# A change to a kernel

A Trainium2 kernel in Tile. Each change is traced through the code before it is run; then its result is given, and at the end why.

## The inputs

From the reference program:

~~~python
D_MODEL = 1024
BATCH = 1
SEQ = 1024
DEPTH = 1
DEC_BATCH = 8
DEC_SEQ = 16
PAST_LEN = 1024
CHUNK = 64
HEAD_DIM = 64
N_HEADS = D_MODEL // HEAD_DIM
N_HEADS_SB = N_HEADS // 2
N_HEADS_CB = N_HEADS - N_HEADS_SB
W_SB = N_HEADS_SB * HEAD_DIM
W_CB = N_HEADS_CB * HEAD_DIM
MIX_WIDTH = W_SB + W_CB
BAND_CHUNKS = 8
BAND = BAND_CHUNKS * CHUNK
REL_MAX = 128
D_FF = -(-8 * D_MODEL // (3 * 256)) * 256
PLE_DIM = 256
QBLOCK = 128
EPS = 1e-6
kernel_name = "hymba_stickbreak_chunkband_stream_step"
_drawn_inputs = setup_inputs
def setup_inputs(seed: int = 0) -> dict:
    key = jax.random.key(seed)
    ks = jax.random.split(key, 24)
    n = jax.random.normal
    f = jnp.float32
    lb = min(BAND, PAST_LEN)
    return {
        "x_prompt": n(ks[0], (BATCH, SEQ, D_MODEL), f),
        "x_sample": n(ks[1], (DEC_BATCH, DEC_SEQ, D_MODEL), f),
        "p_prompt": n(ks[2], (DEPTH, BATCH, SEQ, PLE_DIM), f),
        "p_sample": n(ks[3], (DEPTH, DEC_BATCH, DEC_SEQ, PLE_DIM), f),
        "cache_sb_k": n(ks[4], (DEPTH, DEC_BATCH, PAST_LEN, N_HEADS_SB, HEAD_DIM), f),
        "cache_sb_v": n(ks[5], (DEPTH, DEC_BATCH, PAST_LEN, N_HEADS_SB, HEAD_DIM), f),
        "cache_cb_k": n(ks[6], (DEPTH, DEC_BATCH, lb, N_HEADS_CB, HEAD_DIM), f),
        "cache_cb_v": n(ks[7], (DEPTH, DEC_BATCH, lb, N_HEADS_CB, HEAD_DIM), f),
        "g_mix": 1.0 + 0.05 * n(ks[8], (DEPTH, D_MODEL), f),
        "w_in": n(ks[9], (DEPTH, D_MODEL, 3 * MIX_WIDTH), f) * D_MODEL ** -0.5,
        "rel_table": 0.5 * n(ks[10], (DEPTH, 2 * REL_MAX + 1, N_HEADS_CB), f),
        "g_out_sb": 1.0 + 0.05 * n(ks[11], (DEPTH, W_SB), f),
        "g_out_cb": 1.0 + 0.05 * n(ks[12], (DEPTH, W_CB), f),
        "w_out": n(ks[13], (DEPTH, MIX_WIDTH, D_MODEL), f) * MIX_WIDTH ** -0.5,
        "g_ffn": 1.0 + 0.05 * n(ks[14], (DEPTH, D_MODEL), f),
        "w_gate": n(ks[15], (DEPTH, D_MODEL, D_FF), f) * D_MODEL ** -0.5,
        "w_up": n(ks[16], (DEPTH, D_MODEL, D_FF), f) * D_MODEL ** -0.5,
        "w_down": n(ks[17], (DEPTH, D_FF, D_MODEL), f) * D_FF ** -0.5,
        "g_ple": 1.0 + 0.05 * n(ks[18], (DEPTH, D_MODEL), f),
        "w_ple_gate": n(ks[19], (DEPTH, D_MODEL, D_MODEL), f) * D_MODEL ** -0.5,
        "w_ple_proj": n(ks[20], (DEPTH, PLE_DIM, D_MODEL), f) * PLE_DIM ** -0.5,
        "g_final": 1.0 + 0.05 * n(ks[21], (D_MODEL,), f),
    }
def setup_inputs(seed=0):
    import zlib
    import numpy as np
    out = dict(_drawn_inputs(seed))
    spreads = {}
    factors = {'g_ple': 21.545}
    for name, (base, spread) in spreads.items():
        noise = np.random.default_rng([zlib.crc32(name.encode()), seed]).standard_normal(out[name].shape)
        drawn = base * np.exp(spread * noise) if base else spread * noise
        out[name] = __import__('jax').numpy.asarray(drawn.astype(out[name].dtype))
    for name, factor in factors.items():
        out[name] = (out[name] * factor).astype(out[name].dtype)
    return out
~~~

## The kernel

This version passes the check below.

~~~python
from contextlib import ExitStack
from itertools import zip_longest
import numpy as np
import concourse.bacc as _bacc
import concourse.bass as bass
import concourse.tile as tile
from concourse import mybir
from concourse._compat import with_exitstack
from concourse.bass_utils import run_bass_kernel_spmd as _run
from concourse.masks import make_identity
F32 = mybir.dt.float32
F32R = mybir.dt.float32r
BF16 = mybir.dt.bfloat16
AF = mybir.ActivationFunctionType
ALU = mybir.AluOpType
AX = mybir.AxisListType
PSUM = bass.MemoryType.PSUM
DRAM = bass.MemoryType.DRAM
P = 128
D = 1024
KT = 8
NP = 8
NT = 9
HD = 64
DFF = 2816
EPS = 1e-6
NEG = -1e30
def interleave(main, side, ratio):
    due = 0.0
    for _ in main:
        due += ratio
        while due >= 1.0:
            due -= 1.0
            if next(side, "end") == "end":
                due = float("-inf")
    for _ in side:
        pass
@with_exitstack
def tile_hymba_step(
    ctx: ExitStack,
    tc: tile.TileContext,
    x_prompt: bass.AP,
    x_sample: bass.AP,
    p_prompt: bass.AP,
    p_sample: bass.AP,
    cache_sb_k: bass.AP,
    cache_sb_v: bass.AP,
    cache_cb_k: bass.AP,
    cache_cb_v: bass.AP,
    g_mix: bass.AP,
    w_in: bass.AP,
    rel: bass.AP,
    rel_new: bass.AP,
    g_out_sb: bass.AP,
    g_out_cb: bass.AP,
    w_out: bass.AP,
    g_ffn: bass.AP,
    w_gate: bass.AP,
    w_up: bass.AP,
    w_down: bass.AP,
    g_ple: bass.AP,
    w_ple_gate: bass.AP,
    w_ple_proj: bass.AP,
    g_final: bass.AP,
    consts: bass.AP,
    y_prompt: bass.AP,
    y_sample: bass.AP,
    sb_k_p: bass.AP,
    sb_v_p: bass.AP,
    cb_k_p: bass.AP,
    cb_v_p: bass.AP,
    sb_k_s: bass.AP,
    sb_v_s: bass.AP,
    cb_k_s: bass.AP,
    cb_v_s: bass.AP,
):
    nc = tc.nc
    V, A, G, T = nc.vector, nc.scalar, nc.gpsimd, nc.tensor
    cst = ctx.enter_context(tc.tile_pool(name="cst", bufs=1))
    dram = ctx.enter_context(tc.tile_pool(name="dram", bufs=1, space=DRAM))
    ident = cst.tile([P, P], F32, name="ident")
    make_identity(nc, ident)
    identb = cst.tile([P, P], BF16, name="identb")
    V.tensor_copy(identb, ident)
    maskb = cst.tile([P, P], BF16, name="maskb")
    G.memset(maskb, 0.0)
    G.affine_select(out=maskb, in_=maskb, pattern=[[-1, P]], compare_op=ALU.is_ge, fill=NEG, base=-1,
                    channel_multiplier=1)
    nhalf = cst.tile([P, 16], F32, name="nhalf")
    V.memset(nhalf, -0.5)
    twice = cst.tile([P, HD], F32, name="twice")
    V.tensor_copy(twice[0:HD], ident[0:HD, 0:HD])
    V.tensor_copy(twice[HD:P], ident[HD:P, HD:P])
    g_out = cst.tile([P, KT], F32, name="g_out")
    zero = cst.tile([P, P], F32, name="zero")
    V.memset(zero, 0.0)
    x_tok = [x_prompt[0, t * P : (t + 1) * P, :] for t in range(NP)] + [x_sample.rearrange("b i d -> (b i) d")]
    p_tok = [p_prompt[0, 0, t * P : (t + 1) * P, :] for t in range(NP)] + [
        p_sample[0].rearrange("b i d -> (b i) d")
    ]
    y_tok = [y_prompt[0, t * P : (t + 1) * P, :] for t in range(NP)] + [y_sample.rearrange("b i d -> (b i) d")]
    def mm3(out, ah, al, bh, bl, start, stop):
        T.matmul(out, lhsT=ah, rhs=bh, start=start, stop=False)
        T.matmul(out, lhsT=ah, rhs=bl, start=False, stop=False)
        T.matmul(out, lhsT=al, rhs=bh, start=False, stop=stop)
    def sub(eng, out, a, hi):
        eng.tensor_tensor(out, a, hi.bitcast(F32), op=ALU.subtract)
    def rstd_of(pool, ss, n, scale, tag):
        r = pool.tile([P, n], F32, name="r_" + tag, tag="r_" + tag)
        V.tensor_scalar(r[:, :n], ss, scale, EPS, op0=ALU.mult, op1=ALU.add)
        G.tensor_tensor(r[:, :n], r[:, :n], nhalf[:, :n], op=ALU.pow)
        return r
    def load_row(pool, src, tag):
        t_ = pool.tile([P, D], F32, name="row_" + tag, tag=tag)
        nc.sync.dma_start(t_, src.broadcast_to([P, D]))
        return t_
    class Chunks:
        def __init__(self, pool, pre, width, raws, pairs):
            self.pool, self.pre, self.width, self.raws, self.pairs = pool, pre, width, raws, pairs
        def raw(self, src, k, n):
            r = self.pool.tile([P, self.width], F32, name=self.pre + "raw", tag=self.pre + "raw", bufs=self.raws)
            v = r[:, : k * n].rearrange("p (k n) -> p k n", k=k)
            nc.sync.dma_start(v, src)
            return v
        def pair(self, k, n):
            out = []
            for part in ("hi", "lo"):
                t_ = self.pool.tile([P, self.width], F32R, name=self.pre + part, tag=self.pre + part, bufs=self.pairs)
                out.append(t_[:, : k * n].rearrange("p (k n) -> p k n", k=k))
            return out
        def parts(self, v, k, n, cuts, eng=None):
            h, l = self.pair(k, n)
            s = k // cuts
            for i in range(cuts):
                o = slice(i * s, (i + 1) * s)
                A.copy(h[:, o], v[:, o])
                sub(eng or G, l[:, o], v[:, o], h[:, o])
            return h, l
        def load(self, src, k, n, cuts=2):
            return self.parts(self.raw(src, k, n), k, n, cuts)
    def cols(w, c, n=256):
        return w[:, c * n : (c + 1) * n].rearrange("(k p) c -> p k c", p=P)
    class Transposed:
        def __init__(self):
            self.t = [[[None, None] for g in range(3)] for n in "hl"]
        def add(self, pool, half, name):
            for n in range(2):
                for g in range(3):
                    self.t[n][g][half] = pool.tile([P, KT // 2, 384], F32R, name=f"{name}{'hl'[n]}{g}{half}")
        def rows(self, g, k):
            return [self.t[n][g][k // 4][:, k % 4] for n in range(2)]
        def tok(self, t, k):
            g, o = divmod(t, 3)
            return [v[:, o * P : (o + 1) * P] for v in self.rows(g, k)]
        def dst(self, t, half):
            g, o = divmod(t, 3)
            return [self.t[n][g][half][:, :, o * P : (o + 1) * P] for n in range(2)]
    def transposed(pst, h, hT, t):
        for half in range(2):
            dh, dl = hT.dst(t, half)
            pt = pst.tile([P, 512], F32, name="pt", tag="T")
            for j in range(4):
                c = (half * 4 + j) * P
                T.transpose(pt[:, j * P : (j + 1) * P], h[:, c : c + P], ident)
            pv = pt.rearrange("p (k n) -> p k n", k=4)
            A.copy(dh, pv)
            sub(V, dl, pv, dh)
    def normed(pool, x, g_row, t, bufs=2):
        h = pool.tile([P, D], F32, name="hrow", tag="hrow", bufs=bufs)
        ss = pool.tile([P, 1], F32, name="ss", tag="ss")
        A.activation(h, x, AF.Square, accum_out=ss)
        r = rstd_of(pool, ss, 1, 1.0 / D, "n")
        V.scalar_tensor_tensor(h, x, r[:, 0:1], g_row, op0=ALU.mult, op1=ALU.mult)
        return h
    qkT = [[[dram.tile([4, P, NT * P], F32, name=f"{nm}T{g}{n}") for n in "hl"] for nm in "qk"] for g in range(2)]
    vhl = [dram.tile([2, NT * P, 512], F32, name=f"v{g}") for g in range(2)]
    mixp = [dram.tile([NP * P, P], F32, name=f"mixp{i}") for i in range(8)]
    proj = dram.tile([NT * P, D], F32, name="proj")
    mixs = [dram.tile([8 * P, HD], F32, name=f"mixs{i}") for i in range(2)]
    kv_prompt = {(0, 1): sb_k_p, (0, 2): sb_v_p, (1, 1): cb_k_p, (1, 2): cb_v_p}
    kv_sample = {(0, 1): sb_k_s, (0, 2): sb_v_s, (1, 1): cb_k_s, (1, 2): cb_v_s}
    def qkv_group(grp, ch, hT, stg, pso, pst):
        def parts(n, src, scale=1.0):
            hl = [stg.tile([P, 384], F32R, name=f"st{x}", tag=f"st{x}")[:, :n] for x in "hl"]
            if scale == 1.0:
                A.copy(hl[0], src)
                sub(V, hl[1], src, hl[0])
            else:
                A.activation(hl[0], src, AF.Copy, scale=scale)
                V.scalar_tensor_tensor(hl[1], src, scale, hl[0].bitcast(F32), op0=ALU.mult, op1=ALU.subtract)
            return [x.bitcast(F32) for x in hl]
        def transposed_out(w, c, g, hl):
            for x in range(2):
                nc.sync.dma_start(qkT[grp][w][x][c, :, g * 384 : (g + 1) * 384], hl[x])
        order = [(w, c) for w in (0, 1, 2) for c in range(2)]
        for i, (w, c) in enumerate(order):
                if i == 0:
                    nxt = ch.load(cols(w_in[0], (grp * 3 + w) * 2 + c), KT, 256, 4)
                wh, wl = nxt
                if i + 1 < len(order):
                    w2, c2 = order[i + 1]
                    nxt = ch.load(cols(w_in[0], (grp * 3 + w2) * 2 + c2), KT, 256, 2)
                if w == 0:
                    for pr in range(2):
                        m = slice(pr * P, (pr + 1) * P)
                        for g in range(3):
                            ps = pso.tile([P, 384], F32, name="ps", tag="O")
                            for k in range(KT):
                                mm3(ps, wh[:, k, m], wl[:, k, m], *hT.rows(g, k), k == 0, k == KT - 1)
                            transposed_out(0, c * 2 + pr, g, parts(384, ps, HD**-0.5))
                            yield
                    continue
                for g in range(3):
                    st = stg.tile([P, 3, 256], F32, name="st", tag="st", bufs=2)
                    for o in range(3):
                        ps = pso.tile([P, 256], F32, name="ps", tag="O")
                        for k in range(KT):
                            mm3(ps, *hT.tok(g * 3 + o, k), wh[:, k], wl[:, k], k == 0, k == KT - 1)
                        (V.tensor_copy if o % 2 else A.copy)(st[:, o], ps)
                        if o < 2:
                            yield
                    if w == 1:
                        for pr in range(2):
                            pt = pst.tile([P, 384], F32, name="pt", tag="T")
                            for o in range(3):
                                T.transpose(pt[:, o * P : (o + 1) * P], st[:, o, pr * P : (pr + 1) * P], ident)
                            transposed_out(1, c * 2 + pr, g, parts(384, pt))
                    else:
                        sv = stg.tile([P, 12, 2, HD], F32R, name="sv", tag="sv", bufs=1)
                        flat = st.rearrange("p t (h d) -> p (t h) d", d=HD)
                        A.copy(sv[:, :, 0, :], flat)
                        sub(G, sv[:, :, 1, :], flat, sv[:, :, 0, :])
                        nc.sync.dma_start(
                            vhl[grp][c, g * 384 : (g + 1) * 384, :].rearrange("(t p) n -> p t n", p=P),
                            sv.bitcast(F32).rearrange("p (t h) x d -> p t (h x d)", t=3),
                        )
                    first = 4 if grp else 0
                    ts_ = [t for t in range(g * 3, g * 3 + 3) if first <= t < NP]
                    if ts_:
                        lo, hi = ts_[0], ts_[-1] + 1
                        nc.sync.dma_start(
                            kv_prompt[grp, w][0, 0, (lo - first) * P : (hi - first) * P, c * 4 : c * 4 + 4, :]
                            .rearrange("(t p) h d -> p t (h d)", p=P),
                            st[:, lo - g * 3 : hi - g * 3],
                        )
                    if g == 2:
                        nc.sync.dma_start(
                            kv_sample[grp, w][0, :, :, c * 4 : c * 4 + 4, :].rearrange("b i h d -> (b i) (h d)"),
                            st[:, 2],
                        )
                    yield
    def decode(ch, dk):
        sel = dk.tile([P, 2, P], F32, name="sel")
        nc.sync.dma_start(sel, consts[:, 0:256].rearrange("p (a b) -> p a b", a=2))
        causal = dk.tile([P, 16], F32, name="causal")
        nc.sync.dma_start(causal, consts[:, 256:272])
        bias = dk.tile([P, 528], F32, name="bias")
        nc.sync.dma_start(bias, rel_new)
        new = {}
        def sample(grp, what):
            if what == "v":
                t_ = dk.tile([P, 2, 4, 2, HD], F32R, name="sv")
                nc.sync.dma_start(t_.bitcast(F32).rearrange("p c h x d -> p c (h x d)"),
                                  vhl[grp][:, NP * P :, :].rearrange("c p n -> p c n"))
                new[grp, what] = [t_[:, :, :, x, :] for x in range(2)]
                return
            for x in range(2):
                t_ = dk.tile([P, 4, P], F32R, name=f"s{what}{x}", tag=f"s{what}{x}")
                nc.sync.dma_start(t_.bitcast(F32), qkT[grp]["qk".index(what)][x][:, :, NP * P :].rearrange("c p n -> p c n"))
                new.setdefault((grp, what), []).append(t_)
        for what in "qk":
            sample(0, what)
        qbd = []
        for i in range(2):
            pair = [dk.tile([P, 4, P], F32R, name=f"qbd{i}{j}") for j in range(2)]
            for t_ in pair:
                G.tensor_copy(t_, zero.unsqueeze(1).broadcast_to([P, 4, P]))
            qbd.append(pair)
        yield
        nkc = [4, 2]
        batch = [{"grp": grp, "b": b} for grp in range(2) for b in range(8)]
        seq = []
        for n in range(17):
            ks = [("k", n, c) for c in range(nkc[batch[n]["grp"]])] if n < 16 else []
            vs = [("v", n - 1, c) for c in range(nkc[batch[n - 1]["grp"]])] if n else []
            for pieces in zip_longest(ks, vs):
                seq += [x for x in pieces if x]
        raws, split = {}, {}
        def fetch(i):
            kind, n, c = seq[i]
            grp, b = batch[n]["grp"], batch[n]["b"]
            src = ((cache_sb_k, cache_cb_k) if kind == "k" else (cache_sb_v, cache_cb_v))[grp]
            src = src[0, b, c * 256 : (c + 1) * 256]
            raws[i] = ch.raw(src.rearrange("(n p) h d -> p n (h d)", p=P), 2, 512)
        def prepare(i):
            kind, n, c = seq[i]
            st, raw = batch[n], raws.pop(i)
            grp, b = st["grp"], st["b"]
            last = c == nkc[grp] - 1
            if kind == "v":
                h, l = ch.parts(raw, 2, 512, 1)
                own = [st["wn"]] if last else []
                split[i] = h, l, flip([st["w"][:, n * P : (n + 1) * P] for n in (2 * c, 2 * c + 1)] + own)
                return
            if c == 0:
                qT = new[grp, "q"]
                q = st["q"] = qbd[n % 2]
                for part in range(2):
                    for half in range(2):
                        s = slice(half * 64, half * 64 + 64)
                        flat = q[part].rearrange("p a b -> p (a b)")[s]
                        dst = bass.AP(
                            tensor=flat.tensor,
                            offset=flat[:, half * 16 : half * 16 + 1].offset,
                            ap=[flat.ap[0], [160, 4], [1, 16]],
                        )
                        G.tensor_copy(dst, qT[part][s, :, b * 16 : b * 16 + 16].bitcast(F32))
                st["w"] = dk.tile([P, nkc[grp] * 256 + 16], F32, name="wdec", tag="w", bufs=2)
                st["mx"] = None
            nk = 272 if last else 256
            kh, kl = ch.pair(4, nk)
            for m in range(2):
                pt = ps["d"].tile([P, 512], F32, name="pt", tag="T")
                for pr in range(4):
                    T.transpose(pt[:, pr * P : (pr + 1) * P], raw[:, m, pr * P : (pr + 1) * P], ident)
                pv = pt.rearrange("p (k n) -> p k n", k=4)
                A.copy(kh[:, :, m * P : (m + 1) * P], pv)
                sub(V, kl[:, :, m * P : (m + 1) * P], pv, kh[:, :, m * P : (m + 1) * P])
            if last:
                kT = new[grp, "k"]
                G.tensor_copy(kh[:, :, 256:272], kT[0][:, :, b * 16 : b * 16 + 16].bitcast(F32))
                G.tensor_copy(kl[:, :, 256:272], kT[1][:, :, b * 16 : b * 16 + 16].bitcast(F32))
                if n == 7:
                    sample(1, "q")
                    sample(1, "k")
            split[i] = kh, kl, None
        def flip(srcs):
            pt = ps["d"].tile([P, 512], F32, name="pt", tag="T")
            for i, src in enumerate(srcs):
                T.transpose(pt[:, i * P : (i + 1) * P], src, ident)
            wt = dk.tile([P, 3, 2, P], F32R, name="wt", tag="wt", bufs=2)[:, : len(srcs)]
            wv = wt.rearrange("p n q (h x i) -> p (n q h) x i", h=4, x=2)
            pv = pt[:, : len(srcs) * P].rearrange("p (m i) -> p m i", i=16)
            A.copy(wv[:, :, 0, :], pv)
            sub(V, wv[:, :, 1, :], pv, wv[:, :, 0, :])
            return wt
        def scores(st, c, kh, kl):
            grp = st["grp"]
            nk = 272 if c == nkc[grp] - 1 else 256
            q, w = st["q"], st["w"][:, c * 256 : c * 256 + nk]
            sc = ps["s"].tile([P, 512], F32, name="sdec", tag="S")[:, :nk]
            for pr in range(4):
                mm3(sc, q[0][:, pr], q[1][:, pr], kh[:, pr], kl[:, pr], pr == 0, pr == 3)
            if grp == 0:
                A.activation(w, sc, AF.Sigmoid)
            else:
                mx = dk.tile([P, 1], F32, name="mx", tag="mx", bufs=4)
                V.tensor_tensor_reduce(w, sc, bias[:, c * 256 : c * 256 + nk], 1.0,
                                       -3e38 if st["mx"] is None else st["mx"], ALU.add, ALU.max, accum_out=mx)
                st["mx"] = mx
        def weights(st):
            n_old = nkc[st["grp"]] * 256
            n_all = n_old + 16
            if st["grp"] == 0:
                w = st["w"]
                G.tensor_tensor(w[:, n_old:], w[:, n_old:], causal, op=ALU.mult)
                keep = dk.tile([P, n_all], F32, name="keep", tag="keep", bufs=1)
                G.tensor_scalar(keep, w, -1.0, 1.0, op0=ALU.mult, op1=ALU.add)
                rev = keep[:, ::-1]
                V.tensor_tensor_scan(rev, rev, zero[:, 0:1].to_broadcast([P, n_all]), 1.0, op0=ALU.mult, op1=ALU.add)
                V.tensor_tensor(w[:, : n_all - 1], w[:, : n_all - 1], keep[:, 1:], op=ALU.mult)
                st["rs"] = None
            else:
                w, mx = st["w"], st["mx"]
                sm = dk.tile([P, 1], F32, name="sm", tag="sm", bufs=2)
                rs = dk.tile([P, 1], F32, name="rs", tag="rs", bufs=2)
                V.tensor_scalar(mx, mx, -1.0, None, op0=ALU.mult)
                A.activation(w, w, AF.Exp, bias=mx, accum_out=sm)
                V.reciprocal(rs, sm)
                st["rs"] = rs
            wn = dk.tile([P, P], F32, name="wn", tag="wn", bufs=2)
            G.tensor_copy(wn, zero[:, :P])
            b = st["b"]
            G.tensor_copy(wn[:, b * 16 : b * 16 + 16], st["w"][:, n_old:])
            st["wn"] = wn
        def outputs(st, c, vh, vl, wt):
            if c == 0:
                st["acc"] = ps["a"].tile([P, 2, 256], F32, name="acc", tag="A")
            acc, last = st["acc"], nkc[st["grp"]] - 1
            def add(wt_, vh_, vl_, first, last):
                for q in range(2):
                    s = wt_[:, q]
                    T.matmul(acc[:, q], lhsT=s, rhs=vh_[:, q], start=(first and q == 0), stop=False)
                    T.matmul(acc[:, q], lhsT=s, rhs=vl_[:, q], start=False, stop=(last and q == 1))
            for n in range(2):
                add(wt[:, n], *[v[:, n].rearrange("p (q c) -> p q c", q=2) for v in (vh, vl)], c == 0 and n == 0, False)
            if c == last:
                if st["b"] == 0:
                    sample(st["grp"], "v")
                add(wt[:, 2], *new[st["grp"], "v"], False, True)
        def finish(st):
            b, acc = st["b"], st["acc"]
            own = dk.tile([P, 2, 64], F32, name="own", tag="own", bufs=2)
            av = acc.rearrange("p q (h d) -> p q h d", h=4)
            for h in range(4):
                s = slice(h * 32, h * 32 + 32)
                (V.tensor_copy if h % 2 else A.copy)(own[s], av[s, :, h, :])
            po = ps["d"].tile([P, 64], F32, name="po", tag="T")
            for q in range(2):
                T.matmul(po, lhsT=sel[:, q], rhs=own[:, q], start=(q == 0), stop=(q == 1))
            ss = dk.tile([P, 1], F32, name="ssd", tag="ssd", bufs=2)
            on = dk.tile([P, 64], F32, name="on", tag="on", bufs=2)
            ow = dk.tile([P, 64], F32, name="ow", tag="ow", bufs=2)
            if st["rs"] is not None:
                V.tensor_scalar(on, po, st["rs"], None, op0=ALU.mult)
            else:
                V.tensor_copy(on, po)
            A.activation(ow, on, AF.Square, accum_out=ss)
            r = rstd_of(dk, ss, 1, 1.0 / HD, "d")
            V.tensor_scalar(ow, on, r[:, 0:1], None, op0=ALU.mult)
            nc.sync.dma_start(mixs[st["grp"]][b * P : (b + 1) * P, :], ow)
        fetch(0)
        fetch(1)
        prepare(0)
        for i, (kind, n, c) in enumerate(seq):
            if i + 2 < len(seq):
                fetch(i + 2)
            late = i + 1 < len(seq) and seq[i + 1][2] == 0 and kind == "k"
            if i + 1 < len(seq) and not late:
                prepare(i + 1)
            h, l, wt = split.pop(i)
            if kind == "k":
                scores(batch[n], c, h, l)
                if c == nkc[batch[n]["grp"]] - 1:
                    weights(batch[n])
            else:
                outputs(batch[n], c, h, l, wt)
                if c == nkc[batch[n]["grp"]] - 1:
                    finish(batch[n])
            if late:
                prepare(i + 1)
            yield
    def attention(ap_, ps, lag):
        def prepare(p8):
            grp, pr = divmod(p8, 4)
            st = {"pr": pr, "grp": grp}
            if grp:
                st["rs"] = ap_.tile([P, NP, 2], F32, name="rsum", tag="rsum", bufs=2)
            return st
        def head(st, hh):
            grp, pr = st["grp"], st["pr"]
            hs = slice(hh * 64, hh * 64 + 64)
            (qh, ql), (kh, kl) = [[qkT[grp][w][x][pr] for x in range(2)] for w in range(2)]
            hd = {}
            for nm, parts in (("qq", (ql, qh) if hh else (qh, ql)), ("kkh", (kh, kh))):
                t_ = ap_.tile([P, D], F32R, name=nm, tag=nm, bufs=2)
                for i in range(2):
                    nc.sync.dma_start(t_[i * 64 : i * 64 + 64].bitcast(F32), parts[i][hs, :D])
                hd[nm] = t_
            if hh == 0:
                st["kl"] = ap_.tile([P, D], F32R, name="kl", tag="kl", bufs=2)
                nc.sync.dma_start(st["kl"].bitcast(F32), kl[:, :D])
            hd["kl"], hd["qh"] = st["kl"][hs], hd["qq"][hs]
            vv = ap_.tile([P, NP, 2, HD], F32R, name="vv", tag="vv", bufs=2)
            hc = ((pr % 2) * 2 + hh) * P
            nc.sync.dma_start(
                vv.bitcast(F32).rearrange("p t x d -> p t (x d)"),
                vhl[grp][pr // 2, : NP * P, hc : hc + P].rearrange("(t p) n -> p t n", p=P),
            )
            hd["v"] = vv
            if st["grp"]:
                toep = ap_.tile([P, D], F32, name="toep", tag="keepa", bufs=3)[:, :640]
                nc.sync.dma_start(toep, rel[st["pr"] * 2 + hh])
                G.memset(toep[0:64, 576:640], NEG)
                G.memset(toep[64:128, 0:64], NEG)
                hd["toep"] = toep
            st[hh] = hd
        def scores(st, hh, t):
            grp, hd = st["grp"], st[hh]
            kb0 = max(0, t - 4) if grp else 0
            n = (t + 1 - kb0) * P
            w = ap_.tile([P, D], F32, name="w", tag="wa", bufs=lag + 1)[:, :n]
            cut = {5: 384, 6: 512, 7: 512, 8: 512}.get(n // P, n)
            qs = slice(t * P, (t + 1) * P)
            mx = None
            for lo, hi in ((0, cut), (cut, n)):
                if lo == hi:
                    break
                sc = ps["s"].tile([P, 512], F32, name="S", tag="S")[:, : hi - lo]
                kc = slice(kb0 * P + lo, kb0 * P + hi)
                diag = not grp and hi == n
                T.matmul(sc, lhsT=hd["qq"][:, qs], rhs=hd["kkh"][:, kc], start=True, stop=False)
                T.matmul(sc, lhsT=hd["qh"][:, qs], rhs=hd["kl"][:, kc], start=False, stop=not diag)
                if diag:
                    T.matmul(sc[:, hi - lo - P :], lhsT=identb, rhs=maskb, start=False, stop=True)
                if not grp:
                    A.activation(w[:, lo:hi], sc, AF.Sigmoid)
                else:
                    m = ap_.tile([P, 1], F32, name="mxp", tag="mxp", bufs=6)
                    V.tensor_tensor_reduce(w[:, lo:hi], sc, hd["toep"][:, 640 - n + lo : 640 - n + hi], 1.0,
                                           -3e38 if mx is None else mx, ALU.add, ALU.max, accum_out=m)
                    mx = m
            if not grp:
                keep = ap_.tile([P, D], F32, name="keep", tag="keepa", bufs=3)[:, :n]
                V.tensor_scalar(keep, w, -1.0, 1.0, op0=ALU.mult, op1=ALU.add)
                rev = keep[:, ::-1]
                V.tensor_tensor_scan(rev, rev, zero[:, 0:1].to_broadcast([P, n]), 1.0, op0=ALU.mult, op1=ALU.add)
                G.tensor_tensor(w[:, : n - 1], w[:, : n - 1], keep[:, 1:], op=ALU.mult)
            else:
                V.tensor_scalar(mx, mx, -1.0, None, op0=ALU.mult)
                A.activation(w, w, AF.Exp, bias=mx, accum_out=st["rs"][:, t, hh : hh + 1])
            return w
        def flip(st, hh, t, w):
            grp = st["grp"]
            g = t // 2
            kb0 = max(0, t - 4) if grp else 0
            base = max(0, 2 * g - 4) if grp else 0
            if t % 2 == 0:
                st["wt"] = [ap_.tile([P, 8, 256], F32R, name=f"wt{n}", tag=f"wta{n}", bufs=2) for n in "hl"]
            wth, wtl = st["wt"]
            nb = t + 1 - kb0
            for c0 in range(0, nb, 4):
                c1 = min(c0 + 4, nb)
                pt = ps["t"].tile([P, 512], F32, name="pt", tag="T")
                for c in range(c0, c1):
                    T.transpose(pt[:, (c - c0) * P : (c - c0 + 1) * P], w[:, c * P : (c + 1) * P], ident)
                pv = pt[:, : (c1 - c0) * P].rearrange("p (k n) -> p k n", n=P)
                ks = slice(kb0 + c0 - base, kb0 + c1 - base)
                qs = slice((t % 2) * P, (t % 2) * P + P)
                A.copy(wth[:, ks, qs], pv)
                sub(V, wtl[:, ks, qs], pv, wth[:, ks, qs])
            return st["wt"]
        def outputs(st, hh, g, wt):
            wth, wtl = wt
            grp = st["grp"]
            og, gq = divmod(g, 2)
            base = max(0, 2 * g - 4) if grp else 0
            nkb = 2 * g + 2 - base
            if gq == 0:
                st["po"] = ps["o"].tile([P, 512], F32, name="po", tag="O")
            po = st["po"]
            order = [2 * g] + [kb for kb in range(base, 2 * g + 2) if kb != 2 * g]
            for i, kb in enumerate(order):
                c0, c1 = 0, 256
                if kb == 2 * g + 1:
                    c0 = P
                if grp and kb == 2 * g - 4:
                    c1 = P
                vs = st[hh]["v"][:, kb].rearrange("p a d -> p (a d)")
                dst = po[:, gq * 256 + c0 : gq * 256 + c1]
                T.matmul(dst, lhsT=vs, rhs=wth[:, kb - base, c0:c1], start=(i == 0), stop=False)
                T.matmul(dst, lhsT=vs, rhs=wtl[:, kb - base, c0:c1], start=False, stop=(i == nkb - 1))
            if gq == 1:
                ob = ap_.tile([P, 512], F32, name="ob", tag="ob", bufs=3)
                A.copy(ob, po)
                st.setdefault(("ob", hh), []).append(ob)
        def finish(st, hh):
            pr, grp = st["pr"], st["grp"]
            pt = ps["t"].tile([P, 512], F32, name="pt", tag="T")
            for og, ob in enumerate(st.pop(("ob", hh))):
                for j in range(4):
                    o = (og * 4 + j) * HD
                    T.matmul(pt[:, o : o + HD], lhsT=ob[:, j * P : (j + 1) * P], rhs=twice, start=True, stop=True)
            osb = ap_.tile([P, NP, HD], F32, name="osb", tag="osb", bufs=1)
            A.copy(osb.rearrange("p t d -> p (t d)"), pt)
            sq = ap_.tile([P, NP, HD], F32, name="sq", tag="sq", bufs=1)
            A.activation(sq, osb, AF.Square)
            ss = ap_.tile([P, NP], F32, name="sso", tag="sso", bufs=2)
            V.tensor_reduce(ss, sq, axis=AX.X, op=ALU.add)
            if grp:
                rs = st["rs"][:, :, hh]
                V.reciprocal(rs, rs)
                V.tensor_tensor(ss, ss, rs, op=ALU.mult)
                V.tensor_tensor(ss, ss, rs, op=ALU.mult)
                r = rstd_of(ap_, ss, NP, 1.0 / HD, "o")
                G.tensor_tensor(r, r, rs, op=ALU.mult)
            else:
                r = rstd_of(ap_, ss, NP, 1.0 / HD, "o")
            if hh == 0:
                st["on"] = ap_.tile([P, NP, P], F32, name="on", tag="on", bufs=1)
            on = st["on"]
            G.tensor_tensor(on[:, :, hh * HD : hh * HD + HD], osb, r.unsqueeze(2).broadcast_to([P, NP, HD]), op=ALU.mult)
            if hh == 1:
                nc.sync.dma_start(mixp[grp * 4 + pr][:, :].rearrange("(t p) c -> p t c", p=P), on)
        def run(p8s):
            units = [(pr, hh, t) for pr in p8s for hh in range(2) for t in range(NP)]
            ws, wts = {}, {}
            for i in range(len(units) + lag + 2 + 2):
                if i < len(units):
                    pr, hh, t = units[i]
                    if t == 3:
                        if hh == 0:
                            head(st[pr], 1)
                        elif pr < 7:
                            st[pr + 1] = prepare(pr + 1)
                            head(st[pr + 1], 0)
                    ws[i] = scores(st[pr], hh, t)
                j = i - lag
                if 0 <= j < len(units):
                    pr, hh, t = units[j]
                    wts[j] = flip(st[pr], hh, t, ws.pop(j))
                k = j - 1
                if 0 <= k < len(units):
                    pr, hh, t = units[k]
                    wt = wts.pop(k)
                    if t % 2:
                        outputs(st[pr], hh, t // 2, wt)
                m = k - 2
                if 0 <= m < len(units) and units[m][2] == NP - 1:
                    finish(st[units[m][0]], units[m][1])
                yield
        st = {0: prepare(0)}
        head(st[0], 0)
        return run
    left, right = ExitStack(), ExitStack()
    ps = {}
    def pool(stack, name, side, bufs=1):
        return stack.enter_context(tc.tile_pool(name=name, bufs=bufs, side=side, reuse_waits="tile"))
    def banks(stack, side, **n):
        for k, m in n.items():
            ps[k] = stack.enter_context(
                tc.tile_pool(name=f"ps_{k}_{len(pool_names)}", bufs=m, space=PSUM, side=side, reuse_waits="tile")
            )
            pool_names.append(k)
    pool_names = []
    def advance(main, side, ratio, steps=None):
        due, n = 0.0, 0
        while steps is None or n < steps:
            if next(main, "end") == "end":
                break
            n += 1
            due += ratio
            while due >= 1.0:
                due -= 1.0
                next(side, None)
        return n
    banks(right, "right", d=2, a=1)
    banks(left, "left", t=2, o=2, s=1)
    ch = Chunks(pool(left, "w1", "left"), "w", 2048, 1, 2)
    hp = pool(left, "h1", "left")
    stg = pool(left, "stg", "left", 2)
    hT = Transposed()
    hT.add(hp, 0, "hT")
    hT.add(hp, 1, "hT")
    with tc.tile_pool(name="x1", bufs=2, side="right") as xp:
        for t in range(NT):
            x = xp.tile([P, D], F32, name="x", tag="x", bufs=4)
            nc.sync.dma_start(x, x_tok[t])
            if t == 0:
                g_row = load_row(xp, g_mix[0:1, :], "grow")
            transposed(ps["t"], normed(xp, x, g_row, t, 3), hT, t)
    for i, g in enumerate((g_out_sb, g_out_cb)):
        nc.sync.dma_start(g_out[:, i * 4 : i * 4 + 4], g.rearrange("o (k p) -> p (o k)", p=P))
    first = qkv_group(0, ch, hT, stg, ps["o"], ps["t"])
    for _ in range(32):
        next(first)
    dstack = ExitStack()
    dp = pool(dstack, "dA", "right")
    dec = decode(Chunks(dp, "d", 1088, 2, 2), dp)
    advance(first, dec, 0.6)
    advance(qkv_group(1, ch, hT, stg, ps["o"], ps["t"]), dec, 0.9)
    left.close()
    banks(left, "left", s=2, t=2, o=1)
    at = pool(left, "at", "left")
    att = attention(at, ps, 3)(range(8))
    pstack = ExitStack()
    pp = pool(pstack, "pp", "left", 2)
    def embed():
        wc = Chunks(pp, "p", 1024, 1, 2)
        wj = [wc.load(w_ple_proj[0][:, c * 512 : c * 512 + 512].rearrange("(k p) c -> p k c", p=P), 2, 512)
              for c in range(2)]
        for t in range(NT):
            pn = pp.tile([P, 256], F32, name="pn", tag="pn")
            nc.sync.dma_start(pn, p_tok[t])
            pt = ps["t"].tile([P, 512], F32, name="pt", tag="T")
            for j in range(2):
                T.transpose(pt[:, j * P : (j + 1) * P], pn[:, j * P : (j + 1) * P], ident)
            pT = [pp.tile([P, 2, P], F32R, name=f"pT{n}", tag=f"pT{n}") for n in "hl"]
            pv = pt[:, :256].rearrange("p (k n) -> p k n", k=2)
            A.copy(pT[0], pv)
            sub(V, pT[1], pv, pT[0])
            for c in range(2):
                ps_ = ps["s"].tile([P, 512], F32, name="pj", tag="S")
                for k in range(2):
                    mm3(ps_, pT[0][:, k], pT[1][:, k], wj[c][0][:, k], wj[c][1][:, k], k == 0, k == 1)
                o = pp.tile([P, 512], F32, name="pjo", tag="pjo", bufs=1)
                A.copy(o, ps_)
                nc.sync.dma_start(proj[t * P : (t + 1) * P, c * 512 : c * 512 + 512], o)
                yield
    def both(a, b, start, ratio):
        due = 0.0
        for n, _ in enumerate(a):
            yield
            if n < start:
                continue
            due += ratio
            while due >= 1.0:
                due -= 1.0
                next(b, None)
    pj = embed()
    advance(both(att, pj, 4, 0.5), dec, 0.4, 4 * 2 * NP)
    for _ in pj:
        pass
    pstack.close()
    advance(att, dec, 0.7, 48)
    for _ in dec:
        pass
    dstack.close()
    right.close()
    hT = Transposed()
    hT.add(pool(ctx, "h3", "right"), 0, "hU")
    xr = pool(ctx, "xr", "right")
    x1 = [xr.tile([P, D], F32, name=f"x1_{t}") for t in range(NT)]
    mp = pool(dstack, "mp", "right", 2)
    wp = Chunks(pool(dstack, "wA", "right"), "w", 1024, 1, 2)
    banks(dstack, "right", m=2)
    ms = [None]
    def mix(k):
        if k % 4 == 0:
            ms[0] = mp.tile([P, 512], F32, name="ms", tag="ms", bufs=1)
            for b in range(8):
                nc.sync.dma_start(ms[0][b * 16 : b * 16 + 16, :].rearrange("p (h d) -> p h d", h=8),
                                  mixs[k // 4][b * P : (b + 1) * P, :].rearrange("(h i) d -> i h d", h=8))
        for g in range(3):
            n = min(3, NP - g * 3)
            m = mp.tile([P, 3, P], F32, name="mixn", tag="mixn", bufs=3)
            nc.sync.dma_start(m[:, :n], mixp[k][g * 384 : g * 384 + n * P, :].rearrange("(t p) c -> p t c", p=P))
            pt = ps["m"].tile([P, 384], F32, name="pt", tag="M")
            for o in range(3):
                t = g * 3 + o
                src = m[:, o] if t < NP else ms[0][:, (k % 4) * P : (k % 4 + 1) * P]
                T.transpose(pt[:, o * P : (o + 1) * P], src, ident)
            h, l = hT.rows(g, k)
            gk = g_out[:, k : k + 1]
            A.activation(h, pt, AF.Copy, scale=gk)
            V.scalar_tensor_tensor(l, pt, gk, h.bitcast(F32), op0=ALU.mult, op1=ALU.subtract)
            yield
    def half_out():
        for k in range(4):
            yield from mix(k)
        for c in range(4):
            wh, wl = wp.load(w_out[0, :512, c * 256 : (c + 1) * 256].rearrange("(k p) c -> p k c", p=P), 4, 256)
            for t in range(NT):
                if c == 0:
                    nc.sync.dma_start(x1[t], x_tok[t])
                acc = ps["m"].tile([P, 256], F32, name="acc", tag="M")
                for k in range(4):
                    mm3(acc, *hT.tok(t, k), wh[:, k], wl[:, k], k == 0, k == 3)
                xs = x1[t][:, c * 256 : (c + 1) * 256]
                V.tensor_tensor(xs, xs, acc, op=ALU.add)
                yield
    side = half_out()
    advance(att, side, 1.5)
    left.close()
    hT.add(pool(ctx, "h3b", "left"), 1, "hU")
    gr = pool(ctx, "gr", "left")
    lstack = ExitStack()
    p3 = pool(lstack, "ph3", "left", 2)
    wo = Chunks(p3, "o", 1024, 1, 4)
    w_b = [
        wo.parts(wo.raw(w_out[0, 512:, c * 256 : c * 256 + 256].rearrange("(k p) c -> p k c", p=P), 4, 256), 4, 256, 1, V)
        for c in range(4)
    ]
    for k in range(4, 8):
        for _ in mix(k):
            next(side, None)
    for _ in side:
        pass
    dstack.close()
    ch = Chunks(pool(ctx, "w3", "right"), "w", 2048, 2, 2)
    ps_o = ctx.enter_context(tc.tile_pool(name="p3o", bufs=4, space=PSUM, reuse_waits="tile"))
    ps_t = ctx.enter_context(tc.tile_pool(name="p3t", bufs=2, space=PSUM, reuse_waits="tile"))
    g_row = load_row(gr, g_ffn[0:1, :], "grow")
    nxt = ch.load(cols(w_gate[0], 0), KT, 256)
    for t in range(NT):
        for half in range(2):
            acc = ps_o.tile([P, 512], F32, name="acc", tag="O")
            for c in range(2):
                wh, wl = w_b[half * 2 + c]
                for k in range(4):
                    mm3(acc[:, c * 256 : c * 256 + 256], *hT.tok(t, 4 + k), wh[:, k], wl[:, k], k == 0, k == 3)
            xs = x1[t][:, half * 512 : half * 512 + 512]
            V.tensor_tensor(xs, xs, acc, op=ALU.add)
        transposed(ps_t, normed(p3, x1[t], g_row, t), hT, t)
    lstack.close()
    with tc.tile_pool(name="ph4", bufs=2) as p4:
        def gated(cf, w, sg, ready=None):
            wh, wl = ready or ch.load(cols((w_gate, w_up)[w][0], cf), KT, 256)
            if w == 0:
                out = (p4.tile([P, 2, NT * P], F32, name="sg", tag="sg", bufs=1),)
            else:
                out = tuple(p4.tile([P, 2, NT * P], F32R, name=f"act{n}", tag=f"act{n}", bufs=1) for n in "hl")
            for f, g in ((0, 0), (0, 1), (1, 0), (1, 1), (0, 2), (1, 2)):
                    ps = ps_o.tile([P, 384], F32, name="ps", tag="O")
                    for k in range(KT):
                        mm3(ps, wh[:, k, f * P : (f + 1) * P], wl[:, k, f * P : (f + 1) * P], *hT.rows(g, k),
                            k == 0, k == KT - 1)
                    s = slice(g * 384, (g + 1) * 384)
                    t_ = p4.tile([P, 384], F32, name="tmp", tag="tmp")
                    if w == 0:
                        A.activation(t_, ps, AF.Sigmoid)
                        V.tensor_tensor(out[0][:, f, s], t_, ps, op=ALU.mult)
                    else:
                        V.tensor_tensor(t_, sg[:, f, s], ps, op=ALU.mult)
                        A.copy(out[0][:, f, s], t_)
                        sub(G, out[1][:, f, s], t_, out[0][:, f, s])
            return out
        def down(cf, act, last=None):
            wh, wl = ch.load(w_down[0, cf * 256 : (cf + 1) * 256, :].rearrange("(f p) c -> p f c", p=P), 2, D)
            for t in range(NT):
                s = slice(t * P, (t + 1) * P)
                for half in range(2):
                    o = slice(half * 512, half * 512 + 512)
                    ps = ps_o.tile([P, 512], F32, name="ps", tag="O")
                    for f in range(2):
                        mm3(ps, act[0][:, f, s], act[1][:, f, s], wh[:, f, o], wl[:, f, o], f == 0, f == 1)
                    V.tensor_tensor(x1[t][:, o], x1[t][:, o], ps, op=ALU.add)
                if last:
                    last(t)
        ncf = DFF // 256
        act = None
        for cf in range(ncf + 1):
            sg = gated(cf, 0, None, nxt if cf == 0 else None)[0] if cf < ncf else None
            if act is not None:
                if cf == ncf:
                    g_row = load_row(gr, g_ple[0:1, :], "grow")
                    down(cf - 1, act, lambda t: transposed(ps_t, normed(p4, x1[t], g_row, t), hT, t))
                else:
                    down(cf - 1, act)
            if cf < ncf:
                act = gated(cf, 1, sg)
    with tc.tile_pool(name="ph5", bufs=2) as p5:
        gf_row = load_row(gr, g_final[0:1, :], "grow")
        for c in range(4):
            wh, wl = ch.load(cols(w_ple_gate[0], c), KT, 256, 2)
            o = slice(c * 256, (c + 1) * 256)
            for t in range(NT):
                pj = p5.tile([P, 256], F32, name="pj", tag="pj", bufs=4)
                nc.sync.dma_start(pj, proj[t * P : (t + 1) * P, o])
                ps = ps_o.tile([P, 256], F32, name="ps", tag="O")
                for k in range(KT):
                    mm3(ps, *hT.tok(t, k), wh[:, k], wl[:, k], k == 0, k == KT - 1)
                sg = p5.tile([P, 256], F32, name="sgp", tag="sgp")
                A.activation(sg, ps, AF.Sigmoid)
                V.tensor_tensor(sg, sg, pj, op=ALU.mult)
                G.tensor_tensor(x1[t][:, o], x1[t][:, o], sg, op=ALU.add)
                if c == 3:
                    nc.sync.dma_start(y_tok[t], normed(p5, x1[t], gf_row, t))
INPUTS = (
    "x_prompt", "x_sample", "p_prompt", "p_sample", "cache_sb_k", "cache_sb_v", "cache_cb_k", "cache_cb_v",
    "g_mix", "w_in", "rel_table", "g_out_sb", "g_out_cb", "w_out", "g_ffn", "w_gate", "w_up", "w_down",
    "g_ple", "w_ple_gate", "w_ple_proj", "g_final",
)
OUT_SHAPES = (
    (1, 1024, 1024), (8, 16, 1024),
    (1, 1, 1024, 8, 64), (1, 1, 1024, 8, 64), (1, 1, 512, 8, 64), (1, 1, 512, 8, 64),
    (1, 8, 16, 8, 64), (1, 8, 16, 8, 64), (1, 8, 16, 8, 64), (1, 8, 16, 8, 64),
)
def _consts():
    c = np.zeros((P, 272), np.float32)
    for h in range(4):
        for x in range(2):
            for i in range(16):
                for q in range(2):
                    c[h * 32 + x * 16 + i, q * P + (q * 4 + h) * 16 + i] = 1.0
    for h in range(8):
        for i in range(16):
            c[h * 16 + i, 256 : 256 + i] = 1.0
    return c
def kernel(**inputs):
    arrays = {}
    for n in INPUTS:
        a = np.ascontiguousarray(np.asarray(inputs[n]))
        if n == "rel_table":
            a = np.pad(a[0, ::-1, :].T, ((0, 0), (639 - 128, 0)), mode="edge")
            a = np.ascontiguousarray(np.lib.stride_tricks.sliding_window_view(a, 640, axis=1)[:, 127::-1])
        elif n == "g_final":
            a = a.reshape(1, D)
        arrays[n] = a
        if n == "rel_table":
            arrays["rel_new"] = np.ascontiguousarray(a[:, :16, :528].reshape(P, 528))
    arrays["consts"] = _consts()
    nc = _bacc.Bacc("TRN2", target_bir_lowering=False, num_devices=1)
    aps = {
        n: nc.dram_tensor(f"in_{n}", a.shape, mybir.dt.from_np(a.dtype), kind="ExternalInput").ap()
        for n, a in arrays.items()
    }
    outs = [
        nc.dram_tensor(f"out_{i}", s, F32, kind="ExternalOutput").ap() for i, s in enumerate(OUT_SHAPES)
    ]
    with tile.TileContext(nc, schedule_with_timeline_sim=True) as tc:
        tile_hymba_step(tc, *aps.values(), *outs)
    r = _run(nc, [{f"in_{n}": a for n, a in arrays.items()}], core_ids=[0])
    return tuple(r.results[0][f"out_{i}"] for i in range(len(OUT_SHAPES)))
~~~

## The check

Each version is built for the chip and then run in the instruction-level simulator with its race detector on. The run must end, and the outputs must be finite and agree with the reference within bounds. A version can fail by a data race, a semaphore race, a deadlock, NaN or inf, wrong values, a read of memory that it has not written, or a refusal by the build. The simulator fills memory that was never written with NaN and refuses most reads of bytes that still belong to an earlier tile. Tile gives a tile its slot at its first write; tiles of one tag take their slots in the order in which the code first writes them, while other ready work may be reordered; a deadlock over slots is found when the kernel is built. The race detector takes semaphore waits and drains, with what follows from them, as order. Queue order serves between TensorE's matmuls and transposes, except in the row-tile case below; on another engine it does not order a compute instruction's write after an earlier compute instruction's read, whatever the distance. It also counts as data races, when nothing orders them, two engines on one PSUM bank and 32-partition quadrant, reads included; two matmuls from different row tiles of one tiling mode into one bank and quadrant; and two Pool instructions in which different Q7 cores both read or both write the same 16 partitions, the cores being counted from each operand's start partition. A wait on an engine's compute instruction covers its earlier compute instructions. Most reads of SBUF or PSUM bytes last written under another tensor's name are refused, padding included.

## Change 1, to the kernel above

~~~diff
--- before.py
+++ after.py
@@ -25,6 +25,7 @@
 DFF = 2816
 EPS = 1e-6
 NEG = -1e30
+N0, R0, R1, R2, R3 = 32, 0.5, 1.4, 0.4, 0.7
 def interleave(main, side, ratio):
     due = 0.0
     for _ in main:
@@ -192,7 +193,7 @@
         def transposed_out(w, c, g, hl):
             for x in range(2):
                 nc.sync.dma_start(qkT[grp][w][x][c, :, g * 384 : (g + 1) * 384], hl[x])
-        order = [(w, c) for w in (0, 1, 2) for c in range(2)]
+        order = [(w, c) for w in (1, 0, 2) for c in range(2)]
         for i, (w, c) in enumerate(order):
                 if i == 0:
                     nxt = ch.load(cols(w_in[0], (grp * 3 + w) * 2 + c), KT, 256, 4)
@@ -649,16 +650,16 @@
             if t == 0:
                 g_row = load_row(xp, g_mix[0:1, :], "grow")
             transposed(ps["t"], normed(xp, x, g_row, t, 3), hT, t)
-    for i, g in enumerate((g_out_sb, g_out_cb)):
-        nc.sync.dma_start(g_out[:, i * 4 : i * 4 + 4], g.rearrange("o (k p) -> p (o k)", p=P))
     first = qkv_group(0, ch, hT, stg, ps["o"], ps["t"])
-    for _ in range(32):
+    for _ in range(N0):
         next(first)
     dstack = ExitStack()
     dp = pool(dstack, "dA", "right")
     dec = decode(Chunks(dp, "d", 1088, 2, 2), dp)
-    advance(first, dec, 0.6)
-    advance(qkv_group(1, ch, hT, stg, ps["o"], ps["t"]), dec, 0.9)
+    advance(first, dec, R0)
+    for i, g in enumerate((g_out_sb, g_out_cb)):
+        nc.sync.dma_start(g_out[:, i * 4 : i * 4 + 4], g.rearrange("o (k p) -> p (o k)", p=P))
+    advance(qkv_group(1, ch, hT, stg, ps["o"], ps["t"]), dec, R1)
     left.close()
     banks(left, "left", s=2, t=2, o=1)
     at = pool(left, "at", "left")
@@ -698,11 +699,11 @@
                 due -= 1.0
                 next(b, None)
     pj = embed()
-    advance(both(att, pj, 4, 0.5), dec, 0.4, 4 * 2 * NP)
+    advance(both(att, pj, 4, 0.5), dec, R2, 4 * 2 * NP)
     for _ in pj:
         pass
     pstack.close()
-    advance(att, dec, 0.7, 48)
+    advance(att, dec, R3, 48)
     for _ in dec:
         pass
     dstack.close()
~~~

### Trace

**Step 1. The hunks.**
- A line of constants: N0=32, R0=0.5, R1=1.4, R2=0.4, R3=0.7.
- `order` in `qkv_group` becomes w = 1, 0, 2. It touches the weight loads, the `qkT` and `vhl` writes, tags `st`, `sth`, `stl`, `sv`, and PSUM tags O and T.
- The `g_out` loads move after `advance(first, ...)`. The literal 32 becomes N0, 0.6 becomes R0, and 0.9 becomes R1.
- 0.4 becomes R2 and 0.7 becomes R3, with the same values.

**Step 2. Weight columns under the new order.** `cols(w_in[0], (grp * 3 + w) * 2 + c)` depends on w and c only. For group 0 the first trip is (1,0), which is chunk 2, columns 512..767: the k columns. The middle trip (0,0) is chunk 0, and the last (2,1) is chunk 5. For group 1 the chunks are 8, 6 and 11. `nxt` is prefetched with `w2, c2` from the same list, so each trip consumes what it loaded. The indices agree.

**Step 3. Yields of one `qkv_group`.** For w == 0 each c has 2 pr by 3 g, so 6 yields, and 12 for both c. For w of 1 or 2 each g yields after o=0, after o=1 and at its end: 3 per g, 9 per c, 18 per w. The total is 48. In the new order k is steps 1..18, q is 19..30, v with c=0 is 31..39, and v with c=1 is 40..48.

**Step 4. Does decode's first step read q and k of group 0 after they are written?** `for _ in range(N0): next(first)` makes 32 steps, and q and k end at 30. `sample(0, "q")` and `sample(0, "k")` run in decode's first step, later still in program order, so Tile records a dependency on those writes. This place is sound with k first as it was with q first.

**Step 5. Decode steps made beside `first`.** The remaining 16 yields at 0.5 give exactly 8 decode steps, since `due` reaches 1.0 on every second one. Decode step 1 ends at the bare `yield` after `qbd`. Step 2 runs the loop at i=0, so step s runs i = s - 2. After 8 steps, i = 0..6 are done.

**Step 6. The `seq` list.** n=0 gives 4 entries, 0..3. n=1..7 give 8 each, 4..59. n=8 has two k pieces of group 1 and four v pieces of batch 7: 60..65. n=9 gives k9c0 at 66, v8c0 at 67, k9c1 at 68 and v8c1 at 69. In all there are 64 + 32 = 96 entries.

**Step 7. Is `sample(0, "v")` late enough?** It sits in `outputs` under `if c == last` and `if st["b"] == 0`. For batch 0 that is v0c3, i=11. Only i=0..6 ran beside `first`, which has ended by then, so `vhl[0]` is fully written. Settled.

**Step 8. Are `sample(1, "q")` and `sample(1, "k")` late enough with R1 = 1.4?** They run in `prepare` of the entry k7c3, which is i=58, called during loop trip 57 because `late` is false for c=3. During group 1 the j-th decode step runs i = 6 + j, so trip 57 is j=51. After m main steps, floor(1.4 m) decode steps have run: m=36 gives 50, m=37 gives 51. At m=37 group 1's k and q, finished at step 30, are already written. The reading is ordered after the writing.

**Step 9. Is `sample(1, "v")` late enough?** Batch 8 has grp 1 and b 0, and `nkc[1]` is 2, so its last piece is v8c1 at i=69. Inside `outputs` the lines `if st["b"] == 0:` and `sample(st["grp"], "v")` run there. With i = 6 + j this is j = 63. The product 1.4 · 45 is 63, so it falls at m=45; rounding in the accumulated `due` could push it to m=46, where the count is 64, and no further.

The lines that write the bytes are `vhl[grp][c, g * 384 : (g + 1) * 384, :]` for w == 2. The sample rows `NP * P :` are 1024..1151, inside g=2 (768..1151). For c=0, g=2 the write comes before yield 39, which is early enough. For c=1, g=2 the yields are 46, 47 and 48, and the write stands after the o loop: it is traced during main step 48.

The read is `vhl[grp][:, NP * P :, :].rearrange("c p n -> p c n")`, both values of c. At m=45 or 46, `vhl[1][1, 1024:1152, :]` has not been written by any traced instruction. A dependency tracker working from traced accesses sees no earlier writer of those rows. It can only place the later write after this read.

**Step 10. Is that also so with the old ratios?** There, 9 steps beside `first` and floor(0.9 · 48) = 43 beside group 1 make 52, which is i up to 50. The v read of group 1 came in the attention phase, after all of `vhl[1]`. The larger R1, giving 8 + 67 = 75 steps, moves it ahead of the producer.

**Step 11. What the early read returns.** Each `vhl` DRAM tile has its own name in a pool of bufs=1, so those rows hold no earlier tile's data. Never-written memory is filled with NaN. The DMA into `sv` reads NaN for c=1. If it reached `sv`, `add(wt[:, 2], *new[st["grp"], "v"], False, True)` would multiply those rows into `acc[:, 1]`; zero weights in `wn` would not help, as zero times NaN is NaN. `finish` would copy `acc` to `own`, and `sel` would sum over partitions into `po`, then `ow` and `mixs[1]`. The sample-token rows of the output would then become NaN. Since `new[1, "v"]` is sampled only for b=0, all eight batches of group 1 use it.

**Step 12. The remaining places.** `g_out` is first read in `mix`, long after both advances, so the moved load is still traced before its reader. Decode finishes after 97 steps; 75 plus floor(64 · 0.4) = 25 passes that, and `next(side, None)` and `for _ in dec` tolerate an exhausted generator. `scores` in decode looks up `ps["s"]` at call time and uses its tile within one call, so `left.close()` cuts no live tile of it. The slots of `sq0` and `sk0` change owner only at n == 7, after the last group 0 use in that same `prepare`. No fault is found here.

**Step 13. Weighing.** One fault stands, and it does not depend on the schedule: program order puts the read of the c=1 sample values two or three main steps before their write. The root is a read of unwritten DRAM; those bytes belong to no earlier tile, so the fill of NaN is what should be met, first in the matmuls of group 1's decode and then in the outputs. The forecast is NaN, with the unwritten-read verdict as the nearest alternative.

Verdict before the run: it produces NaN or inf (chance of passing: 4 in 100).

### Result

The version produced NaN or inf.

~~~text
NonfiniteError: v1_89 has 65536 nan elements, 50%
~~~

## Trying a fix

Step 9 found this fault. `v1_89` is likely the DRAM tile `v1`, `vhl[1]`: `sample(1, "v")` reads 2 * 128 * 512 = 131072 elements, and the unwritten c=1 half is 65536, the printed 50%. The read at j=63 must follow main step 48, so `R1` must stay below 63/47.

~~~diff
--- before.py
+++ after.py
@@ -26,5 +26,5 @@
 EPS = 1e-6
 NEG = -1e30
-N0, R0, R1, R2, R3 = 32, 0.5, 1.4, 0.4, 0.7
+N0, R0, R1, R2, R3 = 32, 0.5, 1.3, 0.4, 0.7
 def interleave(main, side, ratio):
     due = 0.0
~~~

With 1.3, 61 decode steps follow main step 47 and 62 follow step 48, so j=63 comes only in attention, after every `vhl[1]` write. Trip 57, j=51, falls at m=40, after q and k end at 30. The total of 70 leaves 27 steps; 25 run at `R2` and two at `R3`. No tile or space changes. A race hidden by the NaN remains a small risk. Chance of passing: 88 in 100.

The patched version passed the check.

The run confirms that 1.3 passes, with `order` starting at w = 1 and the moved `g_out` loads kept. It cures the fault: decode's 63rd step beside group 1 moves behind main step 48. It gives up five interleaved steps, 62 against 67. Sampling v of group 1 later would also need its first use moved, since `add(wt[:, 2], *new[st["grp"], "v"], False, True)` follows in the same call of `outputs`. No run tested the hunks singly, and the patched version was not run on a chip.

## Why change 1 failed

Tile orders a read only after writers already traced. The interleaving ratio therefore decides whether `sample(st["grp"], "v")` is ordered after the write of `vhl[1]` for c=1, g=2 in main step 48. The check states that the simulator fills unwritten memory with NaN. The first kernel's 0.6 and 0.9 gave 9 + 43 = 52 steps, which left this read to the attention phase.

A chip would be harmed too: stale DRAM bytes would enter every group 1 decode batch (not run).

The trace in hindsight. Step 9 decided it, with 63 steps reached at main step 45 or 46 against a write in step 48. Recounting upholds the 48 yields, the 96 entries, entry 69, 8 + 67 = 75 steps, and the old 52. For the patched version it gives 8 + 62 = 70.

Step 13 is false in "first in the matmuls of group 1's decode": the message reports exactly half of the read view, so the NaN was met at the read of `vhl[1]`, likely the DMA into `sv`.

The result settles the doubt between NaN and an unwritten-read refusal. The spread to `mixs[1]` and the output in step 11 was not observed. No step rested on left-out lines, and no second fault appeared in the patched version.

To carry over. When a change alters how two generators are interleaved, by ratio or by order, count the step at which each read of bytes that the other generator writes, such as `sample(1, "v")`, is issued against the step that issues the last write that it needs.
